# Second layer of the block-compression MLP: replicated activations, scratch storage and PSUM use; finer placement of the feed-forward pre-addition events

A Trainium2 kernel in Tile, reviewed for correctness before it was run.

## The reference

~~~python
import numpy as np
import jax, jax.numpy as jnp
from jax import lax
D_MODEL = 1024
BATCH = 1
SEQ = 256
DEPTH = 1
HEAD_DIM = 64
ROT_DIM = HEAD_DIM // 4
ROPE_THETA = 500000.0
NORM_EPS = 1e-6
NSA_HEADS = 8
NSA_KV_GROUPS = 2
NSA_GROUP_SIZE = NSA_HEADS // NSA_KV_GROUPS
CMP_BLOCK = 32
CMP_STRIDE = 16
SEL_BLOCK = 64
SEL_TOPN = 16
WINDOW = 512
NSA_Q_CHUNK = 32
MOBA_HEADS = 8
MOBA_BLOCK = 256
MOBA_TOPK = 3
MOBA_Q_CHUNK = 16
D_FF = 4 * D_MODEL
NSA_WIDTH = NSA_HEADS * HEAD_DIM
KV_WIDTH = NSA_KV_GROUPS * HEAD_DIM
MOBA_WIDTH = MOBA_HEADS * HEAD_DIM
OFF_KV = NSA_WIDTH
OFF_GN = OFF_KV + 6 * KV_WIDTH
OFF_M = OFF_GN + 3 * NSA_HEADS
OFF_GM = OFF_M + 3 * MOBA_WIDTH
IN_WIDTH = OFF_GM + 2 * D_MODEL
kernel_name = "hybrid_nsa_moba_gated_block"
def rmsnorm(x, g):
    xf = x.astype(jnp.float32)
    y = xf * lax.rsqrt(jnp.mean(xf * xf, axis=-1, keepdims=True) + NORM_EPS)
    return (y * g.astype(jnp.float32)).astype(x.dtype)
def rope_tables(seq):
    inv = ROPE_THETA ** (-jnp.arange(0, ROT_DIM, 2, dtype=jnp.float32) / ROT_DIM)
    ang = jnp.arange(seq, dtype=jnp.float32)[:, None] * inv[None, :]
    return jnp.cos(ang), jnp.sin(ang)
def partial_rope(x, cos, sin):
    half = ROT_DIM // 2
    x1 = x[..., :half].astype(jnp.float32)
    x2 = x[..., half:ROT_DIM].astype(jnp.float32)
    c = cos[:, None, :]
    s = sin[:, None, :]
    rot = jnp.concatenate([x1 * c - x2 * s, x1 * s + x2 * c], axis=-1).astype(x.dtype)
    return jnp.concatenate([rot, x[..., ROT_DIM:]], axis=-1)
def masked_softmax(s, mask):
    s = jnp.where(mask, s.astype(jnp.float32), -jnp.inf)
    m = jnp.max(s, axis=-1, keepdims=True)
    m = jnp.where(jnp.isfinite(m), m, 0.0)
    p = jnp.where(mask, jnp.exp(s - m), 0.0)
    return p / jnp.maximum(jnp.sum(p, axis=-1, keepdims=True), 1e-30)
def compress_blocks(k, pe, w1, w2):
    b, seq, g, d = k.shape
    n_cmp = (seq - CMP_BLOCK) // CMP_STRIDE + 1
    idx = jnp.arange(n_cmp)[:, None] * CMP_STRIDE + jnp.arange(CMP_BLOCK)[None, :]
    kb = k[:, idx] + pe[None, None, :, None, :]
    kb = jnp.transpose(kb, (0, 3, 1, 2, 4)).reshape(b, g, n_cmp, CMP_BLOCK * d)
    return jax.nn.gelu(kb @ w1) @ w2
def cmp_to_sel_overlap(n_cmp, n_blk):
    i = np.arange(n_cmp)[:, None]
    j = np.arange(n_blk)[None, :]
    start = i * CMP_STRIDE
    end = start + CMP_BLOCK - 1
    return ((end >= j * SEL_BLOCK) & (start <= j * SEL_BLOCK + SEL_BLOCK - 1)).astype(np.float32)
def nsa_attention(q, q_rot, kc, vc, ks, vs, kw, vw, gates):
    b, g, r, seq, d = q.shape
    n_cmp = kc.shape[2]
    n_blk = seq // SEL_BLOCK
    n_top = min(SEL_TOPN, n_blk)
    scale = d ** -0.5
    qc_n = NSA_Q_CHUNK
    overlap = jnp.asarray(cmp_to_sel_overlap(n_cmp, n_blk))
    ks_blk = ks.reshape(b, g, n_blk, SEL_BLOCK, d)
    vs_blk = vs.reshape(b, g, n_blk, SEL_BLOCK, d)
    kw_pad = jnp.pad(kw, ((0, 0), (0, 0), (WINDOW, 0), (0, 0)))
    vw_pad = jnp.pad(vw, ((0, 0), (0, 0), (WINDOW, 0), (0, 0)))
    cmp_end = jnp.arange(n_cmp) * CMP_STRIDE + CMP_BLOCK - 1
    blk_ids = jnp.arange(n_blk)
    bi = jnp.arange(b)[:, None, None, None]
    gi = jnp.arange(g)[None, :, None, None]
    def chunk(c):
        t0 = c * qc_n
        t = t0 + jnp.arange(qc_n)
        qq = lax.dynamic_slice_in_dim(q, t0, qc_n, axis=3)
        qr = lax.dynamic_slice_in_dim(q_rot, t0, qc_n, axis=3)
        gc = lax.dynamic_slice_in_dim(gates, t0, qc_n, axis=3)
        s_cmp = jnp.einsum('bgrqd,bgnd->bgrqn', qq, kc) * scale
        p_cmp = masked_softmax(s_cmp, cmp_end[None, :] <= t[:, None])
        o_cmp = jnp.einsum('bgrqn,bgnd->bgrqd', p_cmp.astype(vc.dtype), vc)
        imp = jnp.einsum('bgrqn,nj->bgqj', p_cmp, overlap)
        cur = t // SEL_BLOCK
        jj = blk_ids[None, :]
        forced = (jj == 0) | (jj == cur[:, None]) | (jj == cur[:, None] - 1)
        imp = jnp.where(forced, jnp.inf, imp)
        imp = jnp.where(jj <= cur[:, None], imp, -jnp.inf)
        _, top_i = lax.top_k(imp, n_top)
        ksel = ks_blk[bi, gi, top_i]
        vsel = vs_blk[bi, gi, top_i]
        s_sel = jnp.einsum('bgrqd,bgqnld->bgrqnl', qr, ksel) * scale
        kpos = top_i[..., None] * SEL_BLOCK + jnp.arange(SEL_BLOCK)
        m_sel = kpos <= t[:, None, None]
        p_sel = masked_softmax(s_sel.reshape(b, g, r, qc_n, -1),
                               m_sel[:, :, None].reshape(b, g, 1, qc_n, -1))
        o_sel = jnp.einsum('bgrqm,bgqmd->bgrqd', p_sel.astype(vs.dtype),
                           vsel.reshape(b, g, qc_n, -1, d))
        kwin = lax.dynamic_slice_in_dim(kw_pad, t0, WINDOW + qc_n, axis=2)
        vwin = lax.dynamic_slice_in_dim(vw_pad, t0, WINDOW + qc_n, axis=2)
        wpos = t0 - WINDOW + jnp.arange(WINDOW + qc_n)
        m_win = ((wpos[None, :] <= t[:, None]) & (wpos[None, :] > t[:, None] - WINDOW)
                 & (wpos[None, :] >= 0))
        s_win = jnp.einsum('bgrqd,bgkd->bgrqk', qr, kwin) * scale
        p_win = masked_softmax(s_win, m_win)
        o_win = jnp.einsum('bgrqk,bgkd->bgrqd', p_win.astype(vw.dtype), vwin)
        return gc[..., 0:1] * o_cmp + gc[..., 1:2] * o_sel + gc[..., 2:3] * o_win
    out = lax.map(chunk, jnp.arange(seq // qc_n))
    return jnp.transpose(out, (1, 0, 4, 2, 3, 5)).reshape(b, seq, g * r * d)
def moba_attention(q, k, v):
    b, h, seq, d = q.shape
    n_blk = -(-seq // MOBA_BLOCK)
    pad = n_blk * MOBA_BLOCK - seq
    scale = d ** -0.5
    qc_n = MOBA_Q_CHUNK
    kp = jnp.pad(k, ((0, 0), (0, 0), (0, pad), (0, 0)))
    vp = jnp.pad(v, ((0, 0), (0, 0), (0, pad), (0, 0)))
    k_blk = kp.reshape(b, h, n_blk, MOBA_BLOCK, d)
    v_blk = vp.reshape(b, h, n_blk, MOBA_BLOCK, d)
    k_mean = jnp.mean(k_blk.astype(jnp.float32), axis=3).astype(k.dtype)
    n_top = min(MOBA_TOPK, n_blk)
    blk_ids = jnp.arange(n_blk)
    bi = jnp.arange(b)[:, None, None, None]
    hi = jnp.arange(h)[None, :, None, None]
    def chunk(c):
        t0 = c * qc_n
        t = t0 + jnp.arange(qc_n)
        qq = lax.dynamic_slice_in_dim(q, t0, qc_n, axis=2)
        own = t0 // MOBA_BLOCK
        gate = jnp.einsum('bhqd,bhnd->bhqn', qq, k_mean).astype(jnp.float32)
        gate = jnp.where(blk_ids < own, gate, -jnp.inf)
        top_s, top_i = lax.top_k(gate, n_top)
        valid = top_s > -jnp.inf
        kg = k_blk[bi, hi, top_i]
        vg = v_blk[bi, hi, top_i]
        s_past = jnp.einsum('bhqd,bhqkld->bhqkl', qq, kg).reshape(b, h, qc_n, -1) * scale
        m_past = jnp.broadcast_to(valid[..., None], (b, h, qc_n, n_top, MOBA_BLOCK)).reshape(b, h, qc_n, -1)
        k_own = lax.dynamic_slice_in_dim(kp, own * MOBA_BLOCK, MOBA_BLOCK, axis=2)
        v_own = lax.dynamic_slice_in_dim(vp, own * MOBA_BLOCK, MOBA_BLOCK, axis=2)
        s_own = jnp.einsum('bhqd,bhld->bhql', qq, k_own) * scale
        m_own = (own * MOBA_BLOCK + jnp.arange(MOBA_BLOCK))[None, :] <= t[:, None]
        s = jnp.concatenate([s_past, s_own], axis=-1)
        m = jnp.concatenate([m_past, jnp.broadcast_to(m_own, (b, h, qc_n, MOBA_BLOCK))], axis=-1)
        p = masked_softmax(s, m).astype(v.dtype)
        n_past = n_top * MOBA_BLOCK
        return (jnp.einsum('bhqm,bhqmd->bhqd', p[..., :n_past], vg.reshape(b, h, qc_n, -1, d))
                + jnp.einsum('bhql,bhld->bhqd', p[..., n_past:], v_own))
    out = lax.map(chunk, jnp.arange(seq // qc_n))
    return jnp.transpose(out, (1, 0, 3, 2, 4)).reshape(b, seq, h * d)
def setup_inputs(seed: int = 0) -> dict:
    key = jax.random.key(seed)
    ks = jax.random.split(key, 17)
    f32 = jnp.float32
    def nrm(k, shape, fan_in):
        return jax.random.normal(k, shape, f32) * (fan_in ** -0.5)
    def gain(k, shape):
        return 1.0 + 0.01 * jax.random.normal(k, shape, f32)
    L = DEPTH
    return {
        "x": jax.random.normal(ks[0], (BATCH, SEQ, D_MODEL), f32),
        "norm1_g": gain(ks[1], (L, D_MODEL)),
        "w_in": nrm(ks[2], (L, D_MODEL, IN_WIDTH), D_MODEL),
        "cmp_pe_k": 0.02 * jax.random.normal(ks[3], (L, CMP_BLOCK, HEAD_DIM), f32),
        "cmp_pe_v": 0.02 * jax.random.normal(ks[4], (L, CMP_BLOCK, HEAD_DIM), f32),
        "cmp_k_w1": nrm(ks[5], (L, CMP_BLOCK * HEAD_DIM, HEAD_DIM), CMP_BLOCK * HEAD_DIM),
        "cmp_k_w2": nrm(ks[6], (L, HEAD_DIM, HEAD_DIM), HEAD_DIM),
        "cmp_v_w1": nrm(ks[7], (L, CMP_BLOCK * HEAD_DIM, HEAD_DIM), CMP_BLOCK * HEAD_DIM),
        "cmp_v_w2": nrm(ks[8], (L, HEAD_DIM, HEAD_DIM), HEAD_DIM),
        "w_up_nsa": nrm(ks[9], (L, NSA_WIDTH, D_MODEL), NSA_WIDTH),
        "w_up_moba": nrm(ks[10], (L, MOBA_WIDTH, D_MODEL), MOBA_WIDTH),
        "w_out": nrm(ks[11], (L, D_MODEL, D_MODEL), D_MODEL),
        "norm2_g": gain(ks[12], (L, D_MODEL)),
        "w_ff1": nrm(ks[13], (L, D_MODEL, D_FF), D_MODEL),
        "w_ff2": nrm(ks[14], (L, D_FF, D_MODEL), D_FF),
        "norm_f_g": gain(ks[15], (D_MODEL,)),
    }
def reference(x, norm1_g, w_in, cmp_pe_k, cmp_pe_v, cmp_k_w1, cmp_k_w2, cmp_v_w1, cmp_v_w2,
              w_up_nsa, w_up_moba, w_out, norm2_g, w_ff1, w_ff2, norm_f_g):
    b, seq, _ = x.shape
    cos, sin = rope_tables(seq)
    G, R, d = NSA_KV_GROUPS, NSA_GROUP_SIZE, HEAD_DIM
    for layer in range(DEPTH):
        h = rmsnorm(x, norm1_g[layer])
        proj = h @ w_in[layer]
        q_n = proj[..., :OFF_KV]
        kv_n = proj[..., OFF_KV:OFF_GN]
        g_n = proj[..., OFF_GN:OFF_M]
        qkv_m = proj[..., OFF_M:OFF_GM]
        g_m = proj[..., OFF_GM:]
        q = q_n.reshape(b, seq, NSA_HEADS, d)
        q_r = partial_rope(q, cos, sin)
        kv = kv_n.reshape(b, seq, 6, G, d)
        k_c, v_c, k_s, v_s, k_w, v_w = (kv[:, :, i] for i in range(6))
        k_s = partial_rope(k_s, cos, sin)
        k_w = partial_rope(k_w, cos, sin)
        kc = compress_blocks(k_c, cmp_pe_k[layer], cmp_k_w1[layer], cmp_k_w2[layer])
        vc = compress_blocks(v_c, cmp_pe_v[layer], cmp_v_w1[layer], cmp_v_w2[layer])
        to_q = lambda t: jnp.transpose(t.reshape(b, seq, G, R, d), (0, 2, 3, 1, 4))
        to_kv = lambda t: jnp.transpose(t, (0, 2, 1, 3))
        gates = jnp.transpose(
            jax.nn.sigmoid(g_n.astype(jnp.float32)).reshape(b, seq, G, R, 3),
            (0, 2, 3, 1, 4)).astype(x.dtype)
        y_nsa = nsa_attention(to_q(q), to_q(q_r), kc, vc, to_kv(k_s), to_kv(v_s),
                              to_kv(k_w), to_kv(v_w), gates)
        qkv = qkv_m.reshape(b, seq, 3, MOBA_HEADS, d)
        qm = partial_rope(qkv[:, :, 0], cos, sin)
        km = partial_rope(qkv[:, :, 1], cos, sin)
        vm = qkv[:, :, 2]
        y_moba = moba_attention(to_kv(qm), to_kv(km), to_kv(vm))
        gm = jax.nn.sigmoid(g_m.astype(jnp.float32)).astype(x.dtype)
        g_nsa = gm[..., :D_MODEL]
        g_moba = gm[..., D_MODEL:]
        mixed = g_nsa * (y_nsa @ w_up_nsa[layer]) + g_moba * (y_moba @ w_up_moba[layer])
        x = x + mixed @ w_out[layer]
        h2 = rmsnorm(x, norm2_g[layer])
        u = jax.nn.relu(h2 @ w_ff1[layer])
        x = x + (u * u) @ w_ff2[layer]
    return rmsnorm(x, norm_f_g)
_drawn_inputs = setup_inputs
def setup_inputs(seed=0):
    import zlib
    import numpy as np
    out = dict(_drawn_inputs(seed))
    spreads = {}
    factors = {'norm1_g': 8.0, 'cmp_pe_k': 24.138, 'cmp_pe_v': 64.0, 'norm2_g': 32.715, 'norm_f_g': 32.15}
    for name, (base, spread) in spreads.items():
        noise = np.random.default_rng([zlib.crc32(name.encode()), seed]).standard_normal(out[name].shape)
        drawn = base * np.exp(spread * noise) if base else spread * noise
        out[name] = __import__('jax').numpy.asarray(drawn.astype(out[name].dtype))
    for name, factor in factors.items():
        out[name] = (out[name] * factor).astype(out[name].dtype)
    return out
~~~

## The kernel before

This version passed the check below.

Parts that the change does not touch are left out, as marked.

~~~python
from contextlib import ExitStack
import concourse.bass as bass
import concourse.tile as tile
from concourse import mybir
from concourse._compat import with_exitstack
from concourse.masks import make_identity
F32 = mybir.dt.float32
F32R = mybir.dt.float32r
AF = mybir.ActivationFunctionType
ALU = mybir.AluOpType
AX = mybir.AxisListType.X
NEG = -3.0e38
NWARM = 14
EPS = 1e-6
NCMP = 15
NSEVEN = 14
CHUNKS = (
    [(s, i, n) for i in range(2) for s, n in (("kva", 1536), ("kvb", 1632))]
    + [(s, i, 2048) for s in ("q", "qm", "km", "vm") for i in range(2)]
    + [("gm", i, 2048) for i in range(8)]
    + [("upn", i, 2048) for i in range(2)]
    + [("upm", i, 2048) for i in range(2)]
# ... lines 23 to 27 left out
NCH = len(CHUNKS)
C_Q, C_QM, C_KM, C_VM, C_GM, C_UPN, C_UPM, C_WOUT, C_FF = (
    4, 6, 8, 10, 12, 20, 22, 24, 28)
K_MASK, K_COS, K_SIN, K_CMP, K_BDK, K_BDV, K_N = 0, 128, 160, 192, 222, 252, 380
S_PE, S_W2, S_N = 0, 32, 160
@with_exitstack
def hybrid_layer(ctx: ExitStack, tc: tile.TileContext, gxd, xr, w, w1c, small, const, gf, out):
    nc = tc.nc
    act, dve, pool, pe = nc.scalar, nc.vector, nc.gpsimd, nc.tensor
    PS = bass.MemoryType.PSUM
    wp = ctx.enter_context(tc.tile_pool(name="wp", bufs=3))
    cp = ctx.enter_context(tc.tile_pool(name="cp", bufs=1))
    ps = ctx.enter_context(tc.tile_pool(name="ps", bufs=1, space=PS))
    at_stack = ExitStack()
    ap_ = at_stack.enter_context(tc.tile_pool(name="att", bufs=1))
    early_stack = ExitStack()
    ps_e = early_stack.enter_context(tc.tile_pool(name="ps_e", bufs=1, space=PS))
    ctx.enter_context(tc.manual_schedule())
    def bank(tag, name):
        return ps.tile([128, 512], F32, name=name, tag=tag)
# ... lines 48 to 52 left out
    def acc_tile():
        return next_bank("acc")
    def tp_tile():
        return next_bank("tp")
    pools = {}
    def s_tile(x):
        if "s" not in pools:
            early_stack.close()
            pools["s"] = at_stack.enter_context(tc.tile_pool(name="ps_s", bufs=1, space=PS))
        return pools["s"].tile([128, 2, 512], F32, name="S" + "ab"[x])
    raw, hi, lo = {}, {}, {}
    def raw_tile(c):
        raw[c] = wp.tile([128, 2048], F32, name="raw", bufs=4)
# ... lines 66 to 74 left out
    def split(c, part, parts=2, which=""):
# ... lines 76 to 78 left out
        if c not in hi:
            hi[c] = wp.tile([128, 2048], F32R, name="whi")
            lo[c] = wp.tile([128, 2048], F32R, name="wlo")
# ... lines 82 to 87 left out
    ident = cp.tile([128, 128], F32, name="ident")
    mhalf = cp.tile([128, 4], F32, name="mhalf")
    ones = cp.tile([128, 2], F32, name="ones")
    sm = cp.tile([128, S_N], F32, name="sm")
    kc_ = cp.tile([128, K_N], F32, name="kc")
    kE = ap_.tile([128, 2, 16, 32], F32, name="kE")
    raw1 = ap_.tile([128, 64], F32, name="raw1")
    gsum = ap_.tile([128, 32], F32, name="gsum")
    bdk = ap_.tile([128, 32], F32, name="bdk")
    w1 = ap_.tile([128, 2, 16, 64], F32, name="w1", tag="w1")
    xsq = ap_.tile([128, 8, 256], F32, name="xsq", tag="early")
    gx = cp.tile([128, 16 + 2048], F32, name="gx")
# ... lines 100 to 142 left out
    sin = kc_[:, K_SIN:K_SIN + 32].rearrange("p (t d) -> p t d", t=2)
    cmpm = kc_[:, K_CMP:K_CMP + 30].rearrange("p (t i) -> p t i", t=2)
    def act_tiles(name):
        return [cp.tile([128, 2048 + e], F32R, name=name + n, tag="act" + n.upper())
# ... lines 147 to 151 left out
    for kt in range(8):
        act.activation(hTh[:, kt, :], xT[:, kt, :], AF.Copy, scale=g1[:, kt:kt + 1])
        if kt == 0:
            hi[0] = wp.tile([128, 2048], F32R, name="whi")
            lo[0] = wp.tile([128, 2048], F32R, name="wlo")
            dve.tensor_copy(hi[0][:, 0:384], raw[0][:, 0:384])
            split(0, 0, 4, "l")
        dve.scalar_tensor_tensor(hTl[:, kt, :], xT[:, kt, :], g1[:, kt:kt + 1],
                                 hTh[:, kt, :].bitcast(F32), op0=ALU.mult, op1=ALU.subtract)
        if kt:
            split(kt // 4 * 2, kt % 4, 4)
        if kt < 4:
            split(1, kt, 4)
    stat = cp.tile([128, 8], F32, name="stat")
    rstd = cp.tile([128, 2], F32, name="rstd")
    rstd8 = cp.tile([128, 2], F32, name="rstd8")
# ... lines 168 to 170 left out
    def row_sums(a, b, n):
        dve.tensor_tensor(xsq[:, a:a + n], xsq[:, a:a + n], xsq[:, b:b + n], op=ALU.add)
    def row_norm():
        tp = tp_tile()
        for t in range(2):
            mm(tp[:, 2 * t:2 * t + 2], xsq[:, 0, t * 128:(t + 1) * 128], ones, True, True)
        dve.tensor_scalar(stat[:, 0:2], tp[:, 0:4:2], 1.0 / 1024, EPS, op0=ALU.mult, op1=ALU.add)
        pool.tensor_tensor(rstd, stat[:, 0:2], mhalf[:, 0:2], op=ALU.pow)
    ev = []
    def at(pos, f, *a):
        ev.append((pos, f, a))
    def run_slot(mms):
        n = len(mms)
        es = sorted(ev, key=lambda e: e[0])
        ev.clear()
        j = 0
# ... lines 187 to 196 left out
    def tok(v, turned=False):
        return v.rearrange("p (m b a) -> p m a b" if turned else "p (m a b) -> p m a b",
                           a=2, b=128)
    def mm(o, l, r, start, stop):
        if len(r.shape) > len(o.shape):
            o = o.rearrange("p (b a) -> p b a", a=2)
        pe.matmul(o, l, r, start=start, stop=stop, skip_group_check=True)
    def mm3(o, lh, ll, rh, rl, first, last):
        return [lambda: mm(o, lh, rh, first, False),
                lambda: mm(o, lh, rl, False, False),
                lambda: mm(o, ll, rh, False, last)]
    def mm3_halves(o, lh, ll, rh, rl, first, last):
        r = mm3(o, lh, ll, rh, rl, first, last)[:int(first)]
        return r + [m for x in range(2)
                    for m in mm3(o[:, 256 * x:256 * x + 256], lh, ll,
                                 *(v[:, 128 * x:128 * x + 128] for v in (rh, rl)),
                                 first, last)[int(first):]]
    def xstat(c, n, accs, kts, ks=range(4), x=None, last=7):
        r = []
        xh, xl = x or (hTh, hTl)
        h, l = hi[c], lo[c]
        order = [(t, k) for t in range(2) for k in ks]
        if c < 6 or c == C_WOUT:
            order.sort(key=lambda e: e[1])
        for t, k in order:
            kt = kts[k]
            if True:
                lh, ll = (a[:, kt, t * 128:(t + 1) * 128] for a in (xh, xl))
                r += mm3(accs[t][:, :n], lh, ll, paired(h[:, k * n:(k + 1) * n]),
                         paired(l[:, k * n:(k + 1) * n]), kt == 0, kt == last)
        return r
    def wstat(o, c, off, nk, ncol, ah, al, ks=None, first=0, last=None):
        r = []
        last = nk - 1 if last is None else last
        for k in (range(nk) if ks is None else ks):
            a = k * ncol + off
            r += mm3(o, hi[c][:, a:a + 128], lo[c][:, a:a + 128], paired(ah[:, k, :]),
# ... lines 234 to 254 left out
    kva = ap_.tile([128, 2, 128], F32, name="kva")
    kcd = ap_.tile([128, 2, 4, 2, 64], F32, name="kcd")
    kvb = ap_.tile([128, 2, 408], F32, name="kvb")
    vm = ap_.tile([128, 2, 512], F32, name="vm")
    tm = {"kva": kva, "kvb": kvb, "vm": vm}
    def evac_twice(t, acc):
        act.activation(kcd[:, t], acc[:, 0:256].rearrange("p (a d) -> p a d", a=4)[:, :, None, :]
                       .to_broadcast([128, 4, 2, 64]), AF.Copy, scale=rstd[:, t:t + 1])
    def q_scale():
        act.activation(rstd8, rstd, AF.Copy, scale=0.125)
# ... lines 265 to 270 left out
    def rope(z, nh):
        v = z.rearrange("p t (h d) -> p t h d", d=64)
        b = lambda a: a[:, :, None, :].to_broadcast([128, 2, nh, a.shape[-1]])
        tb = ap_.tile([128, 2, 8, 16], F32, name="rope")[:, :, :nh, :]
        for o, i in ((0, 8), (8, 0)):
            dve.tensor_tensor(tb[:, :, :, o:o + 8], v[:, :, :, i:i + 8], b(sin[:, :, o:o + 8]),
                              op=ALU.mult)
        dve.tensor_tensor(v[:, :, :, 0:16], v[:, :, :, 0:16], b(cos), op=ALU.mult)
        dve.tensor_tensor(v[:, :, :, 0:16], v[:, :, :, 0:16], tb, op=ALU.add)
    def transp_heads(src, dst, *parts):
        turn_heads(src, *parts)
        turned_evac(dst, *parts)
    def turn_heads(src, *parts):
        tps = U["turned"] = [tp_tile() for _ in parts]
        for i, tp in zip(parts, tps):
            for j in range(2):
                for t in range(2):
                    pe.transpose(tp[:, j * 256 + t * 128:j * 256 + t * 128 + 128],
                                 src[:, t, (2 * i + j) * 128:(2 * i + j + 1) * 128], ident)
    def turned_evac(dst, *parts):
        for i, tp in zip(parts, U["turned"]):
            heads_evac(tp.rearrange("p (a q) -> p a q", a=2), dst, i)
    def heads_evac(v, dst, i):
        ps = slice(2 * i, 2 * i + 2)
        if not isinstance(dst, tuple):
            if i == 0:
                act.activation(dst[:, ps, :], v, AF.Copy)
            else:
                dve.tensor_copy(dst[:, ps, :], v)
            return
        split_evac(v, tuple(d[:, ps, :] for d in dst))
    def split_evac(v, dst):
        h, l = dst
        act.activation(h, v, AF.Copy)
        dve.tensor_tensor(l, v, h.bitcast(F32), op=ALU.subtract)
    def qk_tiles(name, n):
        return tuple(ap_.tile([128, n, 256], F32R, name=name + x) for x in "hl")
    def transp_k(src, dst):
        tp = tp_tile()
        for t in range(2):
            pe.transpose(tp[:, t * 128:(t + 1) * 128], src[:, t, :], ident)
        split_evac(tp[:, None, 0:256], dst)
    bdv = [ap_.tile([128, 4, 128], F32R, name="bdv" + x) for x in "hl"]
    bdv_sum = xsq[:, 0:2].rearrange("p a (g d) -> p (a g) d", d=128)
    gl = ap_.tile([128, 4, 30], F32, name="gl")
    gates = (ap_.tile([128, 56], F32, name="gates")[:, 0:48]
             .rearrange("p (b q t h) -> p b q t h", b=3, q=4, t=2))
    U = {}
    def cmp_gather():
        tps = [tp_tile() for _ in range(2)]
        for s, tp in enumerate(tps):
            for g in range(2):
                for t in range(2):
                    pe.transpose(tp[:, g * 256 + t * 128:g * 256 + t * 128 + 128],
                                 kcd[:, t, 2 * s + g].rearrange("p a d -> p (a d)"), ident)
            U["kc", s] = tp
    def gather_evac(s):
        tp = U["kc", s]
        for l2 in range(2):
            p0 = l2 * 64
            v = tp[p0:p0 + 64, l2:]
            v = bass.AP(tensor=v.tensor, offset=v.offset,
                        ap=[list(v.ap[0]), [256, 2], [2, 16], [16, 15]])
            o = kE[p0:p0 + 64, s, :, 0:30].rearrange("p l (g i) -> p g l i", g=2)
            dve.tensor_tensor(
                o, v, pe_sb[p0:p0 + 64, s, None, :, None].to_broadcast([64, 2, 16, 15]),
                op=ALU.add)
    def cmp_mlp1():
        tp = tp_tile()
        for l in range(16):
            for s in range(2):
                g = 64 * s + 32 * (l % 2)
                mm(tp[g:g + 32, 0:64], kE[:, s, l, :], w1[:, s, l, :], l < 2, l >= 14)
        act.activation(raw1, tp[:, 0:64], AF.Copy)
    def cmp_sum():
        tp = tp_tile()
        for s in range(2):
            r = slice(s * 64, (s + 1) * 64)
            mm(tp[r, 0:30], raw1[r, :], gsum[r, 0:30], True, True)
        act.activation(gl[:, 0], tp[:, 0:30], AF.Copy)
        dve.tensor_tensor(gl[:, 1], gl[:, 0], gl[:, 0], op=ALU.mult)
        dve.tensor_scalar(gl[:, 1], gl[:, 1], 0.044715, 1.0, op0=ALU.mult, op1=ALU.add)
        dve.tensor_tensor(gl[:, 1], gl[:, 1], gl[:, 0], op=ALU.mult)
        act.activation(gl[:, 2], gl[:, 1], AF.Tanh, scale=0.7978845608028654)
        dve.scalar_tensor_tensor(gl[:, 3], gl[:, 2], 1.0, gl[:, 0], op0=ALU.add, op1=ALU.mult)
    def cmp_mlp2():
        tk = tp_tile()
        mm(tk[:, 0:30], w2[0:64, :], gl[0:64, 3, :], True, True)
        groups = [slice(g * 32, g * 32 + 30) for g in range(4)]
        for r in groups:
            mm(tk[r, 128:256], gl[64:128, 3, :], w2[64:128, :], True, True)
        dve.tensor_tensor(bdk[:, 0:30], tk[:, 0:30], kc_[:, K_BDK:K_BDK + 30], op=ALU.mult)
        for g, r in enumerate(groups):
            dve.tensor_tensor(bdv_sum[r, g, :], tk[r, 128:256], kc_[r, K_BDV:K_BDV + 128],
                              op=ALU.mult)
    def bdv_high():
        act.activation(bdv[0], bdv_sum, AF.Copy)
    def bdv_low():
        dve.tensor_tensor(bdv[1], bdv_sum, bdv[0].bitcast(F32), op=ALU.subtract)
    def gate_evac():
        for t in range(2):
            g = kvb[:, t, 384:408].rearrange("p (b q h) -> p b q h", b=3, q=4)
            act.activation(gates[:, :, :, t, :], g, AF.Tanh, scale=0.5)
        f = gates.rearrange("p b q t h -> p (b q t h)")
        dve.tensor_scalar(f, f, 1.0, 0.5, op0=ALU.add, op1=ALU.mult)
    qT = ap_.tile([128, 4, 256], F32, name="qT", tag="qT")
    qrT, qmT, kmT = (qk_tiles(n, 4) for n in ("qr", "qm", "km"))
    kswT = qk_tiles("ksw", 2)
    pcs = ap_.tile([128, 2, 4, 32], F32, name="pcs")
    pool.memset(pcs[:, :, :, 30:32], 0.0)
    st4 = (ap_.tile([128, 112], F32, name="st4")[:, 0:64]
           .rearrange("p (a b h) -> p a b h", a=4, h=2))
    def cmp_scores():
        tp = ps_e.tile([128, 512], F32, name="kvbacc0")
        for p in range(4):
            mm(tp[32 * p:32 * p + 32, 0:256], bdk, qT[:, p, :], True, True)
        act.activation(kva.rearrange("p t d -> p (t d)"), tp[:, 0:256], AF.Copy)
    def cmp_softmax():
        tp = ps_e.tile([128, 512], F32, name="kvbacc1")
        for t in range(2):
            pe.transpose(tp[:, t * 128:(t + 1) * 128], kva[:, t, :], ident)
        s4 = tp[:, 0:256].rearrange("p (b x) -> p b x", x=32)[:, :, 0:30]
        s4 = s4.rearrange("p b (h i) -> p b h i", h=2)
        s = (pcs.rearrange("p t q x -> p (t q) x")[:, :, 0:30]
             .rearrange("p b (h i) -> p b h i", h=2))
        for t in range(2):
            b = slice(4 * t, 4 * t + 4)
            dve.tensor_tensor(s[:, b], s4[:, b],
                              cmpm[:, t, None, None, :].to_broadcast([128, 4, 2, NCMP]), op=ALU.add)
        each = lambda a: st4[:, a, :, :, None].to_broadcast([128, 8, 2, NCMP])
        dve.tensor_reduce(st4[:, 0], s, op=ALU.max, axis=AX)
        dve.tensor_scalar(st4[:, 0], st4[:, 0], -1.0e30, None, op0=ALU.max)
        dve.tensor_tensor(s, s, each(0), op=ALU.subtract)
        act.activation(s, s, AF.Exp)
        dve.tensor_reduce(st4[:, 1], s, op=ALU.add, axis=AX)
        dve.tensor_scalar(st4[:, 1], st4[:, 1], 1.0e-30, None, op0=ALU.max)
        dve.reciprocal(st4[:, 2], st4[:, 1])
        a, b = (st4[:, i].rearrange("p (t q) h -> p t q h", t=2) for i in (3, 2))
        dve.tensor_tensor(a, b, gates[:, 0].rearrange("p q t h -> p t q h"), op=ALU.mult)
        dve.tensor_tensor(s, s, each(3), op=ALU.mult)
    def cmp_probs_t():
        tp = tp_tile()
        for t in range(2):
            pe.transpose(tp[:, t * 128:(t + 1) * 128],
                         pcs[:, t].rearrange("p q x -> p (q x)"), ident)
        U["pcT"] = ap_.tile([128, 4, 256], F32R, name="pcT", tag="qT")[:, 0:2]
        split_evac(tp[:, 0:256], (U["pcT"][:, 0], U["pcT"][:, 1]))
    yTh, yTl = {}, {}
    def y_tiles(m, **kw):
        for y, x in ((yTh, "h"), (yTl, "l")):
            y[m] = ap_.tile([128, 4, 256], F32R, name=f"yT{x}{m}", **kw)
    y_tiles("n")
    PAIRS = [[("n", p, 1), ("n", p, 2)] for p in range(4)] + [
        [("m", p, 0), ("m", p + 1, 0)] for p in (0, 2)]
    def s_views(d, t):
        S = U[d]["S"][1 - t]
        n = 128 + 128 * t
        return S[:, :, 0:2 * n].rearrange("p j (x k) -> p j x k", x=2)
    def d_scores(d):
        U[d] = {"S": [s_tile(x) for x in range(2)], "P": ap_.tile([128, 4, 384], F32, name="P"),
                "st": ap_.tile([128, 4, 8], F32, name="ust", bufs=2)}
        rows = [slice(j * 64, (j + 1) * 64) for j in range(2)]
        kind, p, _ = PAIRS[d][0]
        if kind == "n":
            for t, n in ((1, 256), (0, 128)):
                S = s_views(d, t)
                for i, (a, b_) in enumerate(((0, 0), (0, 1), (1, 0))):
                    for j, r in enumerate(rows):
                        mm(S[:, j], qrT[a][r, p, t * 128:(t + 1) * 128], kswT[b_][r, :, 0:n],
                           i == 0, i == 2)
            return
        for x in range(2):
            for i, (a, b_) in enumerate(((0, 0), (0, 1), (1, 0))):
                for t, n in ((1, 256), (0, 128)):
                    for j, r in enumerate(rows):
                        mm(s_views(d, t)[:, j, x], qmT[a][r, p + x, t * 128:(t + 1) * 128],
                           kmT[b_][r, p + x, 0:n], i == 0, i == 2)
    def d_max(d):
        st = U[d]["st"]
        for t in (1, 0):
            S = s_views(d, t)
            v = S[:, :, :, 128 * t:128 * t + 128]
            dve.tensor_tensor(v, v, cmask[:, None, None, :].to_broadcast([128, 2, 2, 128]),
                              op=ALU.add)
            o = st[:, 1, 4 * t:4 * t + 4].rearrange("p (x j) -> p j x", x=2)
            dve.tensor_reduce(o, S, op=ALU.max, axis=AX, negate=True)
    def d_exp(d, t):
        S, st, P = s_views(d, t), U[d]["st"], U[d]["P"]
# ... lines 459 to 464 left out
    def d_norm(d):
        st, P = U[d]["st"], U[d]["P"]
        dve.tensor_scalar(st[:, 2], st[:, 2], 1.0e-30, None, op0=ALU.max)
        dve.reciprocal(st[:, 3], st[:, 2])
        kind, p, _ = PAIRS[d][0]
        if kind == "n":
            v = st[:, 3].rearrange("p (t x h) -> p x t h", t=2, x=2)
            dve.tensor_tensor(v, v, gates[:, 1:3, p], op=ALU.mult)
        for t, a, c in ((0, 0, 128), (1, 128, 384)):
            v = P[:, :, a:c]
            dve.tensor_tensor(v, v, st[:, 3, 4 * t:4 * t + 4, None].to_broadcast([128, 4, c - a]),
                              op=ALU.mult)
    def d_turn(d):
        S, P = U[d]["S"], U[d]["P"]
        U[d]["PT"] = ap_.tile([128, 4, 384], F32, name="PT")
        for t, cs in ((1, (128, 256)), (0, (0,))):
            T = s_views(d, t)
# ... lines 482 to 495 left out
    def d_cmp(d):
        kind, p, _ = PAIRS[d][0]
        if kind == "n":
            for m in mm3(U["y"][:, p % 2], bdv[0][:, p], bdv[1][:, p], U["pcT"][:, 0],
                         U["pcT"][:, 1], True, False):
                m()
    def d_pv(d):
        PT = U[d]["PT"]
        for x, (kind, p, b) in enumerate(PAIRS[d]):
            y = U["y"][:, p % 2]
            for t, n0 in ((0, 0), (1, 128)):
                for j in range(2):
# ... lines 508 to 511 left out
                    rhs = PT[:, 2 * x + j, 0:256] if t == 0 else PT[:, 2 * x + j, 256:384]
                    mm(y[j * 64:(j + 1) * 64, n0:256], v, rhs,
                       t == 0 and kind == "m", t == 1 and (kind == "m" or b == 2))
    def d_yevac(d):
# ... lines 516 to 521 left out
        act.activation(h, y, AF.Copy)
        dve.tensor_tensor(l, y, h.bitcast(F32), op=ALU.subtract)
    def unit_events(s):
        d = (s - 9) // 2
# ... lines 526 to 548 left out
    second = [ps_e.tile([128, 512], F32, name=f"kvbacc{t}") for t in range(2)]
# ... lines 550 to 588 left out
    for sec, c0 in groups:
        if sec in ("q", "qm", "km"):
            tm[sec] = ap_.tile([128, 2, 512], F32, name="qtm", bufs=2)
        if sec == "q":
            accs = [ps_e.tile([128, 512], F32, name=f"{sec}acc{t}") for t in range(2)]
        else:
            accs = [acc_tile(), acc_tile()]
        for i in range(2):
# ... lines 597 to 646 left out
            run_slot(xstat(c, n, accs, range(4 * i, 4 * i + 4)))
    def two_blocks(c, ah, al, late=8, whole=None):
        if late < 8:
            outs = [acc_tile()[:, 0:256] for _ in range(2)]
# ... lines 651 to 661 left out
    sgs = [ap_.tile([128, 2, 1024], F32, name="sga", tag="early")]
    def gm_tanh(g, t, acc):
        if g == 2 and t == 0:
            sgs.append(ap_.tile([128, 2, 1024], F32, name="sgb", tag="w1"))
# ... lines 666 to 687 left out
    def upn_evac(i, t, acc):
        v = up_views(i, t)[0]
        dve.scalar_tensor_tensor(v, v, 1.0, acc, op0=ALU.add, op1=ALU.mult)
    def upm_evac(i, t, acc):
        va, vb = up_views(i, t)
        dve.scalar_tensor_tensor(vb, vb, 1.0, acc, op0=ALU.add, op1=ALU.mult)
        dve.tensor_tensor(va, va, vb, op=ALU.add)
    def mix_turn(i):
        T = U["mix", i] = s_tile(i)
# ... lines 697 to 709 left out
    def mix_low(i, x):
        T, h, l = mix_views(i, x)
        dve.scalar_tensor_tensor(l, T, 0.5, h.bitcast(F32), op0=ALU.mult, op1=ALU.subtract)
    for sec, c0, kind, evac in (("upn", C_UPN, "n", upn_evac), ("upm", C_UPM, "m", upm_evac)):
        for i in range(2):
# ... lines 715 to 734 left out
    FB = {}
    xg = gx[:, 16:].rearrange("p (t d) -> p t d", t=2)
    def open_ff():
        at_stack.close()
        FB["p"] = ctx.enter_context(tc.tile_pool(name="ff", bufs=1))
        FB["o"] = ctx.enter_context(tc.tile_pool(name="ps_o", bufs=1, space=PS))
        p = FB["p"]
        p.tile([128, 96], F32, name="gap")
        FB["h2h"] = p.tile([128, 8, 256], F32R, name="h2h")
        FB["h2l"] = p.tile([128, 8, 256], F32R, name="h2l")
        p.tile([128, 16], F32, name="gap2")
        FB["gfb"] = p.tile([128, 1024], F32, name="gfb")
        FB["x1"] = p.tile([128, 2, 1024], F32, name="x1")
        FB["scr"] = p.tile([128, 1024], F32, name="fscr")
        FB["fst"] = p.tile([128, 64], F32, name="fst")
    def gamma_rows(j):
        r = slice(32 * j, 32 * j + 32)
        pool.dma_start(FB["gfb"][r], gf[None, :].to_broadcast([32, 1024]))
    def x1_add(h, t, acc):
        x, v = (a[:, t, 512 * h:512 * h + 512] for a in (xg, FB["x1"]))
        for s in (slice(0, 256), slice(256, 512)) if h and t else (slice(0, 512),):
            dve.tensor_tensor(v[:, s], x[:, s], acc[:, s], op=ALU.add)
    def x1_turn(h):
        for k2 in (2 * h, 2 * h + 1):
            T = U["x1T", k2] = o_bank(k2).rearrange("p (m q) -> p m q", m=2)
# ... lines 760 to 767 left out
    def h2_low(h):
        for k in range(4 * h, 4 * h + 4):
            dve.scalar_tensor_tensor(FB["h2l"][:, k, :], U["x1T", k // 2][:, k % 2],
                                     g2[:, k:k + 1], FB["h2h"][:, k, :].bitcast(F32),
                                     op0=ALU.mult, op1=ALU.subtract)
    def lo_late(pos, c):
        for k in range(2):
            at(pos, split, c + 2, k, 2, "l")
        at(pos + 0.01, load, c + 6)
    def o_bank(k):
        return FB["o"].tile([128, 512], F32, name=f"o{k}")
# ... lines 779 to 812 left out
    A = {}
    def squares(i, outs, whole):
        r = FB["p"].tile([128, 2, 256], F32, name="ur", bufs=2)
        aq = FB["p"].tile([128, 8, 128], F32, name="aq", bufs=2)
        A[i] = [aq]
        if whole is None:
            for m in range(2):
                act.activation(r[:, m], outs[m], AF.Relu)
        else:
            act.activation(r.rearrange("p a q -> p (a q)"), whole, AF.Relu)
        act.activation(aq[:, 0:4].rearrange("p (m a) b -> p m a b", a=2),
                       tok(r.rearrange("p m q -> p (m q)"), True), AF.Square)
    def act_parts(i, which):
        a, b = (1, 8) if i < NSEVEN else (0, 4)
        aq = A[i][0]
        if which == "h":
            if i == 0:
                FB["p"].tile([128, 64], F32, name="gap3")
            if i == 15:
                A[i] += [FB["p"].tile([128, 4, 128], F32R, name=n + "z", tag=n, bufs=2)
                         for n in ("sh", "sl")]
            else:
                A[i] += [FB["p"].tile([128, 7, 128], F32R, name=n, bufs=2) for n in ("ah", "al")]
            act.activation(A[i][1][:, 0:b - a], aq[:, a:b], AF.Copy)
        else:
            dve.tensor_tensor(A[i][2][:, 0:b - a], aq[:, a:b], A[i][1][:, 0:b - a].bitcast(F32),
                              op=ALU.subtract)
    def rstd2():
        fst = FB["fst"]
        for t in range(2):
            act.activation(FB["scr"], FB["x1"][:, t, :], AF.Square, accum_out=fst[:, t:t + 1])
        dve.tensor_scalar(fst[:, 2:4], fst[:, 0:2], 1.0 / 1024, EPS, op0=ALU.mult, op1=ALU.add)
        dve.reciprocal(fst[:, 4:6], fst[:, 2:4])
        dve.tensor_scalar(fst[:, 6:7], fst[:, 5:6], 1.0 / 32, None, op0=ALU.mult)
    W, singles = {}, {}
    def seven(c):
        return c < NCH and CHUNKS[c][0] == "ff2" and CHUNKS[c][1] < NSEVEN
    def sums(c):
        b = raw[c].rearrange("p (b n) -> p b n", b=4)
        T = W[c]
        aq = A[CHUNKS[c][1]][0]
        dve.tensor_tensor(T[:, 0], b[:, 1], b[:, 0], op=ALU.add)
        dve.tensor_tensor(aq[:, 4:6], aq[:, 1:3], aq[:, 0, None, :].to_broadcast([128, 2, 128]),
                          op=ALU.subtract)
        dve.tensor_tensor(T[:, 2], b[:, 3], T[:, 0], op=ALU.add)
        dve.tensor_tensor(aq[:, 6], aq[:, 1], aq[:, 5], op=ALU.add)
        dve.tensor_tensor(T[:, 3], b[:, 2], T[:, 2], op=ALU.add)
        dve.tensor_tensor(aq[:, 7], aq[:, 3], aq[:, 6], op=ALU.subtract)
    def wt_tile(shape, dtype, name, i):
        if i % 3 == 2:
            return cp.tile(shape, dtype, name=name + "c", tag="actH")
        return FB["p"].tile(shape, dtype, name=name, tag="wt", bufs=2)
    def sum_load(i):
        if i < NSEVEN:
            T = W[C_FF + 3 + 2 * i] = wt_tile([128, 4, 512], F32, "wt", i)
            pool.dma_start(T[:, 1], w["ff2"][i, :, 1536:2048])
            pool.dma_start(T[:, 1], w["ff2"][i, :, 0:512], accum_op=ALU.add)
    def w_singles(c, which):
        v = raw[c][:, 512:2048]
        if which == "h":
            singles[c] = [FB["p"].tile([128, 1536], F32R, name=n, tag=n, bufs=2)
                          for n in ("sh", "sl")]
            act.activation(singles[c][0], v, AF.Copy)
        else:
            dve.tensor_tensor(singles[c][1], v, singles[c][0].bitcast(F32), op=ALU.subtract)
    def w_parts(c, which):
        v = W[c].rearrange("p b n -> p (b n)")
        if which == "h":
            hi[c] = wp.tile([128, 2048], F32R, name="whi")
            lo[c] = wp.tile([128, 2048], F32R, name="wlo")
            act.activation(hi[c], v, AF.Copy)
        else:
            dve.tensor_tensor(lo[c], v, hi[c].bitcast(F32), op=ALU.subtract)
    SEVEN = (("1", 0, 0), ("7", 3, 4), ("5", 4, 3), ("6", 5, 5), ("2", 2, 1), ("3", 6, 2),
             ("4", 1, 6))
    P = {}
# ... lines 889 to 900 left out
    def combine(step):
# ... lines 902 to 904 left out
        def into(t, s, y):
            dve.scalar_tensor_tensor(x1[:, t, s], y, fst[:, 4 + t:5 + t], x1[:, t, s],
                                     op0=ALU.mult, op1=ALU.add)
        if step == 0:
            act.activation(u, P["6"], AF.Copy)
            into(1, lo_, P["1"])
            dve.tensor_tensor(u, P["1"], u, op=ALU.subtract)
        elif step == 1:
            dve.scalar_tensor_tensor(v, u, -1.0, P["5"], op0=ALU.mult, op1=ALU.subtract)
            dve.tensor_tensor(u, u, P["7"], op=ALU.add)
            into(0, lo_, u)
        else:
            into(1, hi_, v)
            dve.tensor_tensor(v, v, P["7"], op=ALU.subtract)
            into(0, hi_, v)
    PARTS = {0: [(0, 0, 512), (0, 512, 512)], 1: [(1, 0, 512), (1, 512, 512)]}
    LAST = [(1, 512, 256), (1, 768, 256)]
# ... lines 922 to 935 left out
    def slot_events(c):
        if seven(c + 2):
            if c + 2 == C_FF + 3:
                at(0.1, w_singles, c + 2, "h")
                at(0.12, sums, c + 2)
                at(0.15, w_parts, c + 2, "h")
                at(0.2, w_singles, c + 2, "l")
                at(0.3, load, c + 6)
                at(0.35, w_parts, c + 2, "l")
                at(0.36, sum_load, 3)
            else:
                at(0.01, w_parts, c + 2, "h")
                at(0.1, w_parts, c + 2, "l")
                at(0.11, sum_load, CHUNKS[c + 2][1] + 3)
                at(0.4, act_parts, CHUNKS[c + 2][1], "h")
                at(0.6, act_parts, CHUNKS[c + 2][1], "l")
        elif c + 2 < NCH - 1:
            if c == C_FF + 2:
                at(0.03, act_parts, 0, "h")
                at(0.07, act_parts, 0, "l")
            if c < C_FF + 2:
                if c == C_FF:
                    at(0.05, split, c + 2, 0, 2, "h")
                    at(0.06, split, c + 2, 0, 2, "l")
                    at(0.3, split, c + 2, 1, 2, "h")
                    at(0.31, split, c + 2, 1, 2, "l")
                else:
                    at(0.05, split, c + 2, 0, 1, "h")
                    at(0.46, split, c + 2, 0, 1, "l")
                at(0.51, load, c + 6)
            else:
                if seven(c + 3):
                    at(0.05, w_singles, c + 3, "h")
                    at(0.06, sums, c + 3)
                    at(0.3, w_singles, c + 3, "l")
                    at(0.31, load, c + 6)
                at(0.08, split, c + 2, 0, 1, "h")
                at(0.46, split, c + 2, 0, 1, "l")
                at(0.51, load, c + 6 + seven(c + 3))
        if c == NCH - 4:
            hi[c + 3], lo[c + 3] = (wt_tile([128, 2048], F32R, n, i)
                                    for n, i in (("whz", 14), ("wlz", 15)))
            at(0.55, split, c + 3, 0, 1)
        if c == NCH - 5:
            at(0.75, act_parts, 14, "h")
            at(0.76, act_parts, 14, "l")
    fst, x1, scr = None, None, None
    for i in range(3):
        sum_load(i)
    for c in range(C_FF, NCH - 2):
        sec, i, _ = CHUNKS[c]
        if c == C_FF:
            at(0.01, x1_add, 1, 1, accs[1])
            at(0.2, x1_turn, 1)
            at(0.21, h2_high, 1)
            at(0.22, h2_low, 1)
        slot_events(c)
        for f, a in prev:
            at(0.02, f, *a)
        prev = []
        if sec == "ff1":
# ... lines 997 to 1024 left out
    def final_a(p, j):
# ... lines 1026 to 1029 left out
        if p == LAST[1]:
            act.activation(scr[:, s], y, AF.Square, scale=fst[:, 6:7], accum_out=last_sum)
            return
        dve.scalar_tensor_tensor(x, y, fst[:, 4 + t:5 + t], x1[:, t, s], op0=ALU.mult,
                                 op1=ALU.add)
        if p == LAST[0]:
            dve.tensor_tensor_reduce(scr[:, s], x, x, 1.0 / 1024, 0.0, ALU.mult, ALU.add,
                                     st[:, j:j + 1])
            two_sums(1)
        else:
            act.activation(scr[:, s], x, AF.Square, scale=1.0 / 32, accum_out=st[:, j:j + 1])
        dve.tensor_tensor(xg[:, t, s], x, FB["gfb"][:, s], op=ALU.mult)
    def two_sums(t):
        st = fst[:, 8 + 6 * t:14 + 6 * t]
        dve.scalar_tensor_tensor(st[:, 3:4], st[:, 0:1], EPS, st[:, 1:2], op0=ALU.add,
                                 op1=ALU.add)
    def final_pow(t):
        st = fst[:, 8 + 6 * t:14 + 6 * t]
# ... lines 1048 to 1050 left out
        else:
            pool.tensor_tensor(st[:, 4:5], st[:, 3:4], mhalf[:, 0:1], op=ALU.pow)
    def final_b(t, parts):
        st = fst[:, 8 + 6 * t:14 + 6 * t]
        rows = out[t * 128:(t + 1) * 128, :]
        for a, b, eng in parts:
# ... lines 1057 to 1059 left out
            elif t and a >= 768:
                dve.scalar_tensor_tensor(v, ops[LAST[1]][:, 0:256], st[:, 4:5], v, op0=ALU.mult,
                                         op1=ALU.mult)
            else:
                dve.tensor_scalar(v, v, st[:, 4:5], None, op0=ALU.mult)
            (nc.scalar if eng and t else nc.sync).dma_start(rows[:, a:b], v)
    def last_gamma():
        act.activation(xg[:, 1, 768:1024], FB["gfb"][:, 768:1024], AF.Copy, scale=fst[:, 5:6])
        act.activation(fst[:, 7:8], fst[:, 3:4], AF.Sqrt)
    def first_part():
        dve.scalar_tensor_tensor(ops[LAST[1]][:, 0:256], x1[:, 1, 768:1024], fst[:, 3:4],
                                 whole[:, 256:512], op0=ALU.mult, op1=ALU.add)
    last_sum = o_bank(0)[:, 0:1]
    at(0.0, last_gamma)
# ... lines 1074 to 1087 left out
def _blocks(a, rows, cols):
    R, C = a.shape
# ... lines 1090 to 1095 left out
def _layout(np, inp):
# ... lines 1097 to 1128 left out
    cols = [np.asarray(inp[n])[0].reshape(16, 128).T for n in ("cmp_pe_k", "cmp_pe_v")]
    w2 = np.concatenate([np.asarray(inp[n])[0] for n in ("cmp_k_w2", "cmp_v_w2")], 0)
    cols += [w2, w2]
    small = np.concatenate(cols, 1)
    t = np.arange(256)
    inv = (500000.0 ** (-np.arange(0, 16, 2) / 16.0)).astype(f)
    ang = (t.astype(f)[:, None] * inv[None, :]).astype(np.float64)
    cos, sin = np.cos(ang).astype(f), np.sin(ang).astype(f)
    rows = lambda a: a.reshape(2, 128, -1).transpose(1, 0, 2).reshape(128, -1)
    r = np.arange(128)
    con = np.zeros((128, K_N), f)
    con[:, K_MASK:K_MASK + 128] = np.where(r[None, :] <= r[:, None], 0.0, NEG)
    con[:, K_COS:K_COS + 32] = rows(np.concatenate([cos, cos], 1))
    con[:, K_SIN:K_SIN + 32] = rows(np.concatenate([-sin, sin], 1))
# ... lines 1143 to 1149 left out
def kernel(**inputs):
# ... lines 1151 to 1156 left out
    def ext(name, a):
        arrays[f"in_{name}_dram"] = a
        return nc.dram_tensor(f"in_{name}_dram", a.shape, F32, kind="ExternalInput").ap()
    aps = {k: ext(k, v) for k, v in w.items()}
    args = [ext("gx", gx), ext("xr", xr), aps, ext("w1", w1), ext("small", small), ext("const", con), ext("gf", gf)]
    out = nc.dram_tensor("out_0_dram", (256, 1024), F32, kind="ExternalOutput").ap()
# ... lines 1163 to 1167 left out
~~~

## The change

The value half of the compression MLP needs the same 30 rows in all four 32-row groups. It used to issue four small matmuls for this. Now the gelu output is written four times into a 32-wide padded tile, so one 128-column matmul fills every group at once, in a PSUM bank separate from the key half. The gelu intermediates move into the not-yet-used score tile `pcs` to save SBUF. In the feed-forward part, `sums` is cut into two event-sized pieces so that other VectorE work can run between them.

~~~diff
--- before.py
+++ after.py
@@ -311,9 +311,10 @@
             pe.transpose(tp[:, t * 128:(t + 1) * 128], src[:, t, :], ident)
         split_evac(tp[:, None, 0:256], dst)
     bdv = [ap_.tile([128, 4, 128], F32R, name="bdv" + x) for x in "hl"]
     bdv_sum = xsq[:, 0:2].rearrange("p a (g d) -> p (a g) d", d=128)
-    gl = ap_.tile([128, 4, 30], F32, name="gl")
+    gl4 = ap_.tile([128, 4, 32], F32, name="gl4")
+    pool.memset(gl4[:, :, 30:32], 0.0)
     gates = (ap_.tile([128, 56], F32, name="gates")[:, 0:48]
              .rearrange("p (b q t h) -> p b q t h", b=3, q=4, t=2))
     U = {}
     def cmp_gather():
@@ -346,23 +347,25 @@
         tp = tp_tile()
         for s in range(2):
             r = slice(s * 64, (s + 1) * 64)
             mm(tp[r, 0:30], raw1[r, :], gsum[r, 0:30], True, True)
+        gl = pcs[:, 0, 0:3, 0:30]
         act.activation(gl[:, 0], tp[:, 0:30], AF.Copy)
         dve.tensor_tensor(gl[:, 1], gl[:, 0], gl[:, 0], op=ALU.mult)
         dve.tensor_scalar(gl[:, 1], gl[:, 1], 0.044715, 1.0, op0=ALU.mult, op1=ALU.add)
         dve.tensor_tensor(gl[:, 1], gl[:, 1], gl[:, 0], op=ALU.mult)
         act.activation(gl[:, 2], gl[:, 1], AF.Tanh, scale=0.7978845608028654)
-        dve.scalar_tensor_tensor(gl[:, 3], gl[:, 2], 1.0, gl[:, 0], op0=ALU.add, op1=ALU.mult)
+        each = lambda i: gl[:, i, None, :].to_broadcast([128, 4, 30])
+        dve.scalar_tensor_tensor(gl4[:, :, 0:30], each(2), 1.0, each(0), op0=ALU.add, op1=ALU.mult)
     def cmp_mlp2():
         tk = tp_tile()
-        mm(tk[:, 0:30], w2[0:64, :], gl[0:64, 3, :], True, True)
+        mm(tk[:, 0:30], w2[0:64, :], gl4[0:64, 0, 0:30], True, True)
         groups = [slice(g * 32, g * 32 + 30) for g in range(4)]
-        for r in groups:
-            mm(tk[r, 128:256], gl[64:128, 3, :], w2[64:128, :], True, True)
+        tv = tp_tile()
+        mm(tv[:, 0:128], gl4[64:128].rearrange("p g i -> p (g i)"), w2[64:128, :], True, True)
         dve.tensor_tensor(bdk[:, 0:30], tk[:, 0:30], kc_[:, K_BDK:K_BDK + 30], op=ALU.mult)
         for g, r in enumerate(groups):
-            dve.tensor_tensor(bdv_sum[r, g, :], tk[r, 128:256], kc_[r, K_BDV:K_BDV + 128],
+            dve.tensor_tensor(bdv_sum[r, g, :], tv[r, 0:128], kc_[r, K_BDV:K_BDV + 128],
                               op=ALU.mult)
     def bdv_high():
         act.activation(bdv[0], bdv_sum, AF.Copy)
     def bdv_low():
@@ -846,19 +849,21 @@
         dve.tensor_scalar(fst[:, 6:7], fst[:, 5:6], 1.0 / 32, None, op0=ALU.mult)
     W, singles = {}, {}
     def seven(c):
         return c < NCH and CHUNKS[c][0] == "ff2" and CHUNKS[c][1] < NSEVEN
-    def sums(c):
+    def sums(c, part=3):
         b = raw[c].rearrange("p (b n) -> p b n", b=4)
         T = W[c]
         aq = A[CHUNKS[c][1]][0]
-        dve.tensor_tensor(T[:, 0], b[:, 1], b[:, 0], op=ALU.add)
-        dve.tensor_tensor(aq[:, 4:6], aq[:, 1:3], aq[:, 0, None, :].to_broadcast([128, 2, 128]),
-                          op=ALU.subtract)
-        dve.tensor_tensor(T[:, 2], b[:, 3], T[:, 0], op=ALU.add)
-        dve.tensor_tensor(aq[:, 6], aq[:, 1], aq[:, 5], op=ALU.add)
-        dve.tensor_tensor(T[:, 3], b[:, 2], T[:, 2], op=ALU.add)
-        dve.tensor_tensor(aq[:, 7], aq[:, 3], aq[:, 6], op=ALU.subtract)
+        if part & 1:
+            dve.tensor_tensor(T[:, 0], b[:, 1], b[:, 0], op=ALU.add)
+            dve.tensor_tensor(aq[:, 4:6], aq[:, 1:3], aq[:, 0, None, :].to_broadcast([128, 2, 128]),
+                              op=ALU.subtract)
+        if part & 2:
+            dve.tensor_tensor(T[:, 2], b[:, 3], T[:, 0], op=ALU.add)
+            dve.tensor_tensor(aq[:, 6], aq[:, 1], aq[:, 5], op=ALU.add)
+            dve.tensor_tensor(T[:, 3], b[:, 2], T[:, 2], op=ALU.add)
+            dve.tensor_tensor(aq[:, 7], aq[:, 3], aq[:, 6], op=ALU.subtract)
     def wt_tile(shape, dtype, name, i):
         if i % 3 == 2:
             return cp.tile(shape, dtype, name=name + "c", tag="actH")
         return FB["p"].tile(shape, dtype, name=name, tag="wt", bufs=2)
@@ -965,9 +970,10 @@
                 at(0.51, load, c + 6)
             else:
                 if seven(c + 3):
                     at(0.05, w_singles, c + 3, "h")
-                    at(0.06, sums, c + 3)
+                    at(0.06, sums, c + 3, 1)
+                    at(0.075, sums, c + 3, 2)
                     at(0.3, w_singles, c + 3, "l")
                     at(0.31, load, c + 6)
                 at(0.08, split, c + 2, 0, 1, "h")
                 at(0.46, split, c + 2, 0, 1, "l")
~~~

## The check

The check is the build for the chip, then a run in the instruction-level simulator with its race detector on. The run must end, and the outputs must be finite and agree with the reference within bounds. The ways it can end:

A. it passes
B. a data race: two accesses to the same memory (SBUF, PSUM or DRAM) that nothing orders, a PSUM bank conflict among them
C. a semaphore race: a wait that different increments can meet, or an increment or clear that is not ordered with a wait and can change what the wait sees
D. deadlock or hang: instructions wait on each other for ever, whether the build finds the cycle, the simulator stops, or the run times out
E. NaN or inf turns up in an output or on the way
F. wrong values: finite, but they differ from the reference by more than the check allows
G. a read of memory that was never written or still holds another tile's data, or an access out of bounds
H. the build refuses the kernel: no space, an operand or instruction that the hardware rules do not allow, or a check of the builder such as low-precision accumulation
I. the chip stops the program with an error

## The review, before the run

**Initialisation of `gl4`.** The new stationary operand is `gl4[64:128].rearrange("p g i -> p (g i)")`, 128 columns.
- Columns 0:30 of each group come from the `scalar_tensor_tensor`. Columns 30:32 come from `pool.memset(gl4[:, :, 30:32], 0.0)`, over all 128 partitions.
- 4×30 + 4×2 = 128, so nothing unwritten is read.
- Tile records both writers, so the matmul waits for Pool and VectorE.

**Scratch in `pcs`.** `gl = pcs[:, 0, 0:3, 0:30]` gives three rows of 30 at pitch 32.
- The zeroed columns `pcs[:, :, :, 30:32]`, needed later by `cmp_probs_t`, are not touched.
- The next writer of `pcs` is `cmp_softmax`. It depends on `cmp_scores`, which reads `bdk`, which comes from `gl4`, so every read of `gl` is finished by then.
- `pcs` is bound in Python after `cmp_sum` is defined, but before `second` and the projection-group loop, so the closure resolves.

**Arithmetic.** `each(2)` and `each(0)` broadcast `[128, 30]` to `[128, 4, 30]`, a legal two-free-dimension pattern. The result is the old `gl[:, 3]` repeated four times.
- Row 32g+i of `tv` is gl[:, i]ᵀ·w2, the value formerly in `tk[r, 128:256]`.
- K=64 at partition 64 with M=128 is the row-group shape that `d_scores` already uses for `j=1`.
- `w2` has 128 columns, so N=128 fits one bank.
- Rows 30 and 31 of each group are zero and are not read, since `r` spans 30 rows.
- `tk` and `tv` are separate start/stop groups in separate tiles, so neither clears the other's bits.

**PSUM slots: the place that deserves the least trust.** `cmp_mlp2` now takes two `tp_tile()` slots. Judging by the eight-bank budget, `tp` rotates over two banks.
- For an order …, a, b, `tk`, `tv`, c, d, the new requirement is that b is evacuated before `tv` is written. c and d need only `tk` and `tv` free, and both are drained inside `cmp_mlp2`.
- If b belongs to `cmp_sum`, `transp_k` or `transp_heads`, it is evacuated within the same call.
- The danger is a one-part `turn_heads` whose `turned_evac` comes after `cmp_mlp2`. A two-part hold would already have blocked `tk` in the passing version. The event positions are not shown, so a small deadlock risk stays.
- The flipped parity changes only which physical bank later tiles get.

**SBUF space.** `gl` was 480 B and `gl4` is 512 B, so 32 B more per partition.
- The visible tiles come to about 81920 (`wp`) + 28100 (`cp`) + 102500 (`att`), if `yT` m shares a tag.
- That is close to 212500 of the usable bytes implied by the Trainium skill's "SBUF — State Buffer" (about 208 KiB). Headroom is several hundred bytes at best.
- `gates` and `st4` still carry 32 B and 192 B of padding, which suggests there is slack.
- Later `att` tiles shift by 32 B under the `ff` pool. Tile's release dependencies cover the changed overlaps.

**Split `sums`.** Part 1 at 0.06 writes `T[:, 0]` and `aq[:, 4:6]`. Part 2 at 0.075 reads `T[:, 0]` and `aq[:, 5]`, later on the same engine with Tile's waits.
- At `c == C_FF + 2`, `act_parts(0, "l")` at 0.07 lands between them. It touches `A[0]`, while `sums(C_FF+5)` uses `A[1]`.
- The raw tile is released only after `w_singles … "l"` at 0.3, and the reload is at 0.31.
- `w_parts` and `act_parts` for that chunk run in the next slot, at 0.01 and 0.4.
- The first chunk, `C_FF+3`, keeps the single call with `part=3`.

**Numerics.** The products and contraction length are the same and the added rows are zero, so no drift is expected.

Chances: A 0.76, B 0.02, C 0.01, D 0.08, E 0.01, F 0.02, G 0.03, H 0.06, I 0.01.

Forecast: A

## The result

The version passed the check. It also gave the right result on a Trainium2 chip.

## An earlier try

An earlier version of this change failed with a data race:

~~~text
PsumBankConflict: PSUM bank conflict (core 0): PE WRITE(tp_520) and the earlier PE WRITE(tp_520) both use PSUM bank 3, partitions 0-31, and nothing orders them: the earlier instruction is PE instruction #209 and engine PE is only synchronized with PE instructions through #194. PSUM collision: two Tensor Engine matmuls from different row tiles (stationary operands at SBUF partitions 0 and 64, tiling mode 64x128) write the same PSUM bank quadrant (partitions 0-127 and 0-127) without ordering. The PE array runs different row tiles of one tiling mode concurrently; on trn2 this is NRT error 1004 (PSUM_COLLISION) at 4 or more fp32 columns per matmul and silently wrong sums at 1-2 columns. Order the two with a semaphore wait, or put them on different banks. (neuron-cc's scheduler fences such pairs, in a pass concourse does not run; Tile serializes the accesses to each PSUM bank.)
Prior Instruction I-521 :  PE Matmult wait:S[DVE_49]>=55 out=[dt.float32@tp_520_set:[[512, 128], [1, 30]]] in=[dt.float32@gl4_193_set:[[128, 64], [1, 30]], dt.float32@sm_75_set+32:[[160, 64], [1, 128]]] start_tensor_calc=True stop_tensor_calc=True tile_size=(64, 128) tile_position=(0, 0) 
[cut]
~~~

From that version to this one:

~~~diff
--- before.py
+++ after.py
@@ -354,22 +354,23 @@
         dve.tensor_scalar(gl[:, 1], gl[:, 1], 0.044715, 1.0, op0=ALU.mult, op1=ALU.add)
         dve.tensor_tensor(gl[:, 1], gl[:, 1], gl[:, 0], op=ALU.mult)
         act.activation(gl[:, 2], gl[:, 1], AF.Tanh, scale=0.7978845608028654)
         each = lambda i: gl[:, i, None, :].to_broadcast([128, 4, 30])
         dve.scalar_tensor_tensor(gl4[:, :, 0:30], each(2), 1.0, each(0), op0=ALU.add, op1=ALU.mult)
     def cmp_mlp2():
         tk = tp_tile()
         mm(tk[:, 0:30], w2[0:64, :], gl4[0:64, 0, 0:30], True, True)
         groups = [slice(g * 32, g * 32 + 30) for g in range(4)]
-        mm(tk[:, 128:256], gl4[64:128].rearrange("p g i -> p (g i)"), w2[64:128, :], True, True)
+        tv = tp_tile()
+        mm(tv[:, 0:128], gl4[64:128].rearrange("p g i -> p (g i)"), w2[64:128, :], True, True)
         dve.tensor_tensor(bdk[:, 0:30], tk[:, 0:30], kc_[:, K_BDK:K_BDK + 30], op=ALU.mult)
         for g, r in enumerate(groups):
-            dve.tensor_tensor(bdv_sum[r, g, :], tk[r, 128:256], kc_[r, K_BDV:K_BDV + 128],
+            dve.tensor_tensor(bdv_sum[r, g, :], tv[r, 0:128], kc_[r, K_BDV:K_BDV + 128],
                               op=ALU.mult)
     def bdv_high():
         act.activation(bdv[0], bdv_sum, AF.Copy)
     def bdv_low():
         dve.tensor_tensor(bdv[1], bdv_sum, bdv[0].bitcast(F32), op=ALU.subtract)
     def gate_evac():
         for t in range(2):
             g = kvb[:, t, 384:408].rearrange("p (b q h) -> p b q h", b=3, q=4)
             act.activation(gates[:, :, :, t, :], g, AF.Tanh, scale=0.5)
~~~

## Which parts matter

Each of these was run through the same check:

- the change without its part at lines 355 to 364 (from `dve.scalar_tensor_tensor(gl[:, 3], gl[:, 2], 1.0, gl[:, 0], op0=ALU.ad`) of the kernel before: was refused by the build ("IndexError: index 3 for dimension 1 is out of range [0, 3) for [128, 3, 30]. Note bass does not support negative indexing. /   line 1169, in kernel: hybrid_layer(tc, *args, out) /   line 649, in hybrid_layer: run_slot(xstat(c, n, accs, range(4 * i, 4 * i + 4)))")

## Why

The riskiest place is `cmp_mlp2`, and the earlier try decides it. There both matmuls wrote one tile. The key matmul `mm(tk[:, 0:30], w2[0:64, :], …)` has its stationary operand at partitions 0 to 63. The value matmul has `gl4[64:128]` as its stationary operand, at partitions 64 to 127.

Merging the four value matmuls into one of 128 columns put both in tiling mode 64x128, on different row tiles, both writing partitions 0-127 of bank 3. The tool reported this as a PSUM bank conflict. The columns were disjoint (0:30 and 128:256) and the engine was the same, and neither helped. The Trainium skill's "PSUM — Partial Sum Buffer" says the same: row tiles of one tiling mode may not write one bank and quadrant together.

The passing version adds one line, `tv = tp_tile()`, and writes `tv[:, 0:128]`. The two matmuls now have different banks and need no order between them. Keeping `tk` for both was the small slip, and it failed as shown.

The kernel before passed with both products in `tk`. Its value matmuls had 30-column stationary operands, `gl[64:128, 3, :]`, aimed at 32-partition groups. That presumably gave them a different tiling mode from the key matmul. This is an inference from the message's words "of one tiling mode"; no tool line shows that mode.

Two other places in the kernel follow the same rule. In `cmp_sum` the two row tiles write `tp[r, 0:30]` with `r` at partitions 0-63 and 64-127, so the quadrants differ. In `d_scores` the halves `j` write `S[:, j]` of a `[128, 2, 512]` tile, so the banks differ.

The extra `tp` slot does no harm: the build placed it and the run ended. Both tiles are read inside `cmp_mlp2`, `tk` by the `bdk` product and `tv` by the `bdv_sum` loop.

The scratch `gl = pcs[:, 0, 0:3, 0:30]` holds only three rows. The fourth value now lives in `gl4`. The run without the part at lines 355 to 364 shows that the two belong together: `gl[:, 3]` is then out of range for `[128, 3, 30]`. The view stops at column 30, so the zeros from `pool.memset(pcs[:, :, :, 30:32], 0.0)` survive for `cmp_probs_t`. `cmp_softmax` overwrites the scratch only after the chain `gl4`, `bdk`, `cmp_scores`.

`gl4` is fully written before it is flattened to 128 columns: 4 × 30 by `scalar_tensor_tensor` and 4 × 2 by `pool.memset(gl4[:, :, 30:32], 0.0)`. Leaving out that memset was not run.

In the split `sums`, part 1 at 0.06 writes `T[:, 0]` and `aq[:, 4:6]`, and part 2 at 0.075 reads `T[:, 0]` and `aq[:, 5]` on the same engine. `run_slot` sorts events by position. The reload of the raw buffer stays at 0.31. Swapping the parts was not run.

The evidence does not settle how many banks `tp` rotates over, how much SBUF is spare, or whether the `sums` split gains time.

## On a chip

The version also gave the right result on a Trainium2 chip, as the result states, so nothing about its values is left open for that run. The hazard of the earlier try matters there: the tool message names NRT error 1004 at 4 or more columns and silently wrong sums at 1-2. Whether the change is faster on the chip rests on nothing shown.

## The review in hindsight

The forecast was right. The checks on `gl4`'s 128 columns, the `pcs` scratch and the order of the split `sums` hold up.

The review leaves one gap. On `tk` and `tv` it says, correctly, that they are "separate start/stop groups in separate tiles, so neither clears the other's bits". That concerns the written-bits, and it misses why the second bank is needed. The two matmuls sit on row tiles 0 and 64 of one 64x128 mode and both write all 128 partitions, so one shared bank would have collided, as the earlier try did.

The review came close when it likened the shape to `d_scores` with `j=1`, but it did not note that `d_scores` gives each `j` its own bank. It gave the race 0.02 without working out row tiles, so that suspicion was closed by an incomplete reason. Its least-trusted place, the extra `tp` slot, turned out harmless.

## What to carry to other kernels

When small matmuls are merged into a wider one, work out again for every neighbour in the same PSUM bank the stationary operand's partitions, the tiling mode and the quadrants written. Disjoint columns and program order on the Tensor Engine do not protect two row tiles of one mode that write the same bank and quadrant. For such a pair the tool message asks for a semaphore wait between them or different banks.
